# A change to a kernel

A Trainium2 kernel in raw Bass. Each change is traced through the code before it is run; then its result is given, and at the end why.

## The inputs

From the reference program:

~~~python
D_MODEL = 2048
BATCH = 1
SEQ = 256
DEPTH = 1
D_MIX = D_MODEL
D_SSM = D_MIX // 2
D_ATTN = D_MIX - D_SSM
HEAD_DIM = 64
N_HEADS = D_ATTN // HEAD_DIM
SSM_GROUP = 16
N_SSM_GROUPS = D_SSM // SSM_GROUP
SSM_STATE = 64
DILATIONS = ((128, 1), (512, 4), (2048, 16))
D_FF = ((8 * D_MODEL // 3 + 127) // 128) * 128
DT_MIN = 0.001
DT_MAX = 0.1
EPS = 1e-6
NEG_INF = -1e30
_first_inputs = first_inputs
_narrow_inputs = first_inputs
GRID_W = 64
CTX_LEN = 256
NH_A = 8
DK_A = 128
DV_A = 256
QK_A = NH_A * DK_A
V_A = NH_A * DV_A
CONV_W = 3
CHUNK = 64
M_INIT = -1e30
NH_B = 16
NKV_B = 4
HD_B = 128
Q_B = NH_B * HD_B
KV_B = NKV_B * HD_B
ROT_HALF = HD_B // 2
ROPE_THETA = 10000.0
Q_BLOCK = 128
ALPHA = (2 * DEPTH) ** 0.25
BETA = (8 * DEPTH) ** -0.25
KV_WIDTHS = (2 * QK_A, V_A, 4 * NH_A, KV_B, KV_B)
N_KV = 2 * QK_A + V_A + 4 * NH_A + 2 * KV_B
OUT_WIDTHS = (V_A, V_A, Q_B, Q_B, 2 * D_MODEL)
N_IN = N_KV + 2 * V_A + 2 * Q_B + 2 * D_MODEL
_drawn_inputs = setup_inputs
def setup_inputs(seed=0):
    out = dict(first_inputs(seed))
    for name, value in second_inputs(seed + 1).items():
        if name != "x":
            out[name + "_2"] = value
    return out
def setup_inputs(seed=0):
    import zlib
    import numpy as np
    out = dict(_drawn_inputs(seed))
    spreads = {}
    factors = {}
    for name, (base, spread) in spreads.items():
        noise = np.random.default_rng([zlib.crc32(name.encode()), seed]).standard_normal(out[name].shape)
        drawn = base * np.exp(spread * noise) if base else spread * noise
        out[name] = __import__('jax').numpy.asarray(drawn.astype(out[name].dtype))
    for name, factor in factors.items():
        out[name] = (out[name] * factor).astype(out[name].dtype)
    return out
~~~

## The kernel

This version passes the check below. Parts that the changes do not touch are left out, as marked.

~~~python
from contextlib import ExitStack
import numpy as np
import concourse.bass as bass
from concourse import mybir
F32 = mybir.dt.float32
F32R = mybir.dt.float32r
ALU = mybir.AluOpType
ACT = mybir.ActivationFunctionType
X_AXIS = mybir.AxisListType.X
P = 128
SEQ = 256
D = 2048
KT = D // P
D_FF = 5504
FT = D_FF // P
BLK = 512
# ... lines 17 to 22 left out
EPS = 1e-6
SLOTS = 4
LEAD = 4
BIG_NEG = -1e30
TWO_PI = 6.283185307179586
NH_A, DK_A, DV_A = 8, 128, 256
VA = DV_A + 1
NH_B, NKV_B, HD_B = 16, 4, 128
# ... lines 31 to 48 left out
AT = plan()
TOTAL_CHUNKS = AT["end"][0]
class Steps:
    def __init__(self, eng, sem):
        self.eng, self.sem, self.n = eng, sem, 0
    def did(self, ins):
        self.n += 1
        ins.then_inc(self.sem, 1)
        return self.n
    def settle(self):
        self.eng.wait_ge(self.sem, self.n)
def build(nc, A, out):
    ctx = ExitStack()
    with ctx:
        def sem(name):
            return ctx.enter_context(nc.semaphore(name))
        top = [16512]
        def at(name, shape, dt=F32, offset=None):
            size = 4 * int(np.prod(shape[1:]))
            if offset is None:
                offset = top[0]
                top[0] += -(-size // 32) * 32
            assert offset + size <= 229344, (name, offset, size)
            return nc.alloc_sbuf_tensor_at(name, shape, dt, offset=offset)
        class Region:
            def __init__(self, offset):
                self.o = offset
            def __call__(self, name, shape, dt=F32):
                t = at(name, shape, dt, offset=self.o)
                self.o += -(-4 * int(np.prod(shape[1:])) // 32) * 32
                return t
        resid = at("resid", [P, 2, D])
        act_hi = at("act_hi", [P, KT, SEQ], F32R)
        act_lo = at("act_lo", [P, KT, SEQ], F32R)
# ... lines 83 to 88 left out
        ident = at("ident_sb", [P, P])
        gains = at("gains_sb", [P, 4, KT])
        stat = at("stat", [P, 64])
        stage0_dscale = top[0]
        dscale = at("dscale", [P, 2, P])
        dscale_att = at("dscale_att", [P, 2, P])
        row_stats = at("row_stats", [P, 2, 4, 6])
        token_norm = at("token_norm", [P, 16])
        row_mv = token_norm[:, 0:4].rearrange("p (h v) -> p h v", h=2)
        norm_mean, norm_root, rstd, row_sq = (token_norm[:, 4 + 2 * n:6 + 2 * n] for n in range(4))
        c_pairs = at("c_pairs", [P, KT + 15, 2])
        pick = at("pick", [P, 2, 2])
        b_mod_col = at("b_mod_col", [P, 3 * KT])
        mod_col = at("mod_col", [P, 3 * KT, 2])
        eye32 = at("eye32", [P, 32])
        stage0 = top[0]
        r = Region(stage0)
        g_hi = r("g_hi", [P, FT, SEQ], F32R)
        g_lo = r("g_lo", [P, FT, SEQ], F32R)
        silu_gate = r("silu_gate", [P, 2, BLK])
# ... lines 109 to 114 stand in the diff
        w_raw_ready = [sem(f"w_raw_ready{s}") for s in range(SLOTS)]
        w_hi_done, w_lo_done, w_used = sem("w_hi_done"), sem("w_lo_done"), sem("w_used")
        fetched = [sem("fetched_a"), sem("fetched_b")]
        consts_ready = sem("consts_ready")
        x_ready = [sem(f"x_ready{q}") for q in range(4)]
        tt_turned, tt_hi, tt_lo, pst_evac = sem("tt_turned"), sem("tt_hi"), sem("tt_lo"), sem("pst_evac")
        cn_mean, cn_root, cn_rstd = sem("cn_mean"), sem("cn_root"), sem("cn_rstd")
# ... lines 122 to 129 left out
        cx_loaded, cx_ready, cx_turned, cx_hi, cx_lo = (
            sem("cx_" + n) for n in ("loaded", "ready", "turned", "hi", "lo"))
        steps = None
# ... lines 133 to 135 left out
        def load_chunk(sp, s, src, c=None):
# ... lines 137 to 140 left out
            sp.dma_start(view, src).then_inc(w_raw_ready[s % SLOTS], 16)
        def round_chunk(act, s, c=None, q=None):
# ... lines 143 to 146 left out
            if not isinstance(c, int) or c >= SLOTS:
                act.wait_ge(w_used, c - SLOTS + 1)
            act.activation(w_hi[:, s % SLOTS, :], w_raw[:, s % SLOTS, :], ACT.Copy).then_inc(w_hi_done, 1)
# ... lines 150 to 164 left out
        def block_product(pe, s0, c0, hi, lo, par, nch, pair, between=None, turning=None, n=BLK, halves=False):
            pe.wait_ge(fetched[par], pair + 1)
            for j in range(nch):
# ... lines 168 to 171 left out
                for kk in range(2):
# ... lines 173 to 175 left out
                    for h in range(2):
                        xh, xl = hi[:, k, h * P:(h + 1) * P], lo[:, k, h * P:(h + 1) * P]
# ... lines 178 to 181 left out
                    if halves and kk == 0:
                        between()
                mm.then_inc(w_used, 1)
                if between is not None:
# ... lines 186 to 198 stand in the diff
            for h in range(2):
                act.activation(junk[:, h, :], src[:, h, :], ACT.Square,
                               accum_out=stat[:, h:h + 1]).then_inc(nt_square, 1)
        def norm_root_act(act, name):
            act.wait_ge(nt_mean, turns[name][1] + 1)
            act.activation(stat[:, 4:6], stat[:, 2:4], ACT.Sqrt).then_inc(nt_root, 1)
        def norm_act(act, name, src, junk):
            norm_squares_act(act, src, junk)
            norm_root_act(act, name)
        def norm_mean_dve(dve, name, width=D):
            dve.wait_ge(nt_square, 2 * (turns[name][1] + 1))
            dve.tensor_scalar(stat[:, 2:4], stat[:, 0:2], 1.0 / width, EPS, ALU.mult, ALU.add).then_inc(nt_mean, 1)
        def norm_diag_dve(dve, name):
            dve.wait_ge(nt_root, turns[name][1] + 1)
            steps.did(dve.reciprocal(stat[:, 6:8], stat[:, 4:6]))
            steps.settle()
            for h in range(2):
                dve.tensor_scalar(dscale_of[name][:, h, :], ident[:], stat[:, 6 + h:7 + h], None,
                                  ALU.mult).then_inc(nt_diag, 1)
# ... lines 218 to 220 left out
        def turn_act(act, name, gain=None, dst=0, bias=None, tiles=None):
            t0, _, n, _ = turns[name]
            for k in tiles or range(n):
                act.wait_ge(nt_turned, t0 + k + 1)
                o, i = act_hi[:, dst + k, :], pst[:, (t0 + k) % 4, 0:SEQ]
                if bias is not None:
                    ins = act.activation(o, i, ACT.Identity, scale=gain[:, k:k + 1], bias=bias[:, k:k + 1])
                elif gain is not None:
                    ins = act.activation(o, i, ACT.Copy, scale=gain[:, k:k + 1])
                else:
                    ins = act.activation(o, i, ACT.Copy)
                ins.then_inc(nt_hi, 1)
        def turn_dve(dve, name, gain=None, dst=0, bias=None, tmp=None, tiles=None):
            t0, _, n, _ = turns[name]
            for k in tiles or range(n):
                dve.wait_ge(nt_hi, t0 + k + 1)
                o, i = act_lo[:, dst + k, :], pst[:, (t0 + k) % 4, 0:SEQ]
                hi = act_hi[:, dst + k, :].bitcast(F32)
                if bias is not None:
                    steps.did(dve.tensor_scalar(tmp[:, k % 2, :], i, gain[:, k:k + 1], bias[:, k:k + 1],
                                                ALU.mult, ALU.add))
                    steps.settle()
                    ins = dve.tensor_tensor(o, tmp[:, k % 2, :], hi, ALU.subtract)
                elif gain is not None:
                    ins = dve.scalar_tensor_tensor(out=o, in0=i, scalar=gain[:, k:k + 1], in1=hi,
                                                   op0=ALU.mult, op1=ALU.subtract)
                else:
                    ins = dve.tensor_tensor(o, i, hi, ALU.subtract)
                ins.then_inc(nt_lo, 1)
        class TurnedFirst:
            def __init__(self, pe, *parts, upto=None):
                self.pe, self.tiles, self.upto = pe, [], upto
                for name, src in parts:
                    t0, c0, n, normed = turns[name]
                    self.tiles += [(name, src, t0 + k, k, c0 if normed else None) for k in range(n)]
                self.t0, self.issued = self.tiles[0][2], 0
            def issue(self, upto):
                while self.issued < min(upto, len(self.tiles)):
                    name, src, t, k, c0 = self.tiles[self.issued]
                    self.issued += 1
                    if c0 is not None and k == 0:
                        self.pe.wait_ge(nt_diag, 2 * (c0 + 1))
                    if t >= 4:
                        self.pe.wait_ge(nt_lo, t - 3)
                    for h in range(2):
                        o, lhs = pst[:, t % 4, h * P:(h + 1) * P], src[:, h, k * P:(k + 1) * P]
                        if c0 is not None:
                            mm = self.pe.matmul(o, lhs, dscale_of[name][:, h, :], start=True, stop=True)
                        else:
                            mm = self.pe.transpose(o, lhs, ident[:])
                    mm.then_inc(nt_turned, 1)
            def before_chunk(self, j):
                self.issue(4 * j + 6 if self.upto is None else self.upto[j])
                self.pe.wait_ge(nt_lo, self.t0 + 2 * j + 2)
# ... lines 275 to 286 left out
        ROW_GAINS = (0, 1, 3)
        def rows_hi_act(act, use, p):
            act.wait_ge(tt_turned, ROW_PAIRS * use + p + 1)
            for i in range(2):
                k = 2 * p + i
                ins = act.activation(act_hi[:, k, :], rows_bank(use, p)[:, i * SEQ:(i + 1) * SEQ], ACT.Copy,
                                     scale=gains[:, ROW_GAINS[use], k:k + 1])
# ... lines 294 to 302 left out
        def rows_stats_dve(dve, q):
            for h in range(2):
                steps.did(dve.bn_stats(row_stats[:, h, q, :], resid[:, h, q * BLK:(q + 1) * BLK]))
        def rows_mean_dve(dve, use):
            steps.settle()
            for h in range(2):
                steps.did(dve.bn_aggr(row_mv[:, h, :], row_stats[:, h, :, :]))
            steps.settle()
            steps.did(dve.tensor_tensor(row_sq, row_mv[:, :, 0], row_mv[:, :, 0], ALU.mult))
            steps.settle()
            dve.scalar_tensor_tensor(out=norm_mean, in0=row_mv[:, :, 1], scalar=EPS, in1=row_sq,
                                     op0=ALU.add, op1=ALU.add).then_inc(cn_mean, 1)
# ... lines 315 to 320 left out
        class RowsFirst:
            def __init__(self, pe, use, loaded=None):
                self.pe, self.use, self.loaded = pe, use, loaded
            def before_chunk(self, j):
                for p in range(2 * j, 2 * j + 2) if j < 2 else (4, 5) if j == 2 else (6, 7) if j == 4 else ():
                    if self.loaded is not None and p % 2 == 0:
                        self.pe.wait_ge(self.loaded[p // 2], 16)
                    if p >= 4:
                        self.pe.wait_ge(tt_lo, ROW_PAIRS * self.use + p - 3)
                    rows_turn_pe(self.pe, self.use, p)
                self.pe.wait_ge(tt_lo, ROW_PAIRS * self.use + j + 1)
# ... lines 332 to 346 left out
        class RowsLast:
            def __init__(self, pe):
                self.pe = pe
            def before_chunk(self, j):
                if j in (1, 2):
                    self.pe.wait_ge(tt_lo, ROW_PAIRS + 4)
                    lam_b_turn_pe(self.pe, j - 1)
                if j == 2:
                    self.pe.wait_ge(pst_evac, 2)
                    for p in (6, 7):
                        rows_turn_pe(self.pe, 1, p)
                self.pe.wait_ge(tt_lo, ROW_PAIRS + max(j, 1) + 1)
# ... lines 359 to 378 left out
        NB = 11
# ... lines 380 to 438 left out
        def ffn_sp(sp, name, w_gate, w_up, w_down, between=None):
# ... lines 440 to 524 left out
                def between():
                    if done[0] in MOD_BEHIND:
                        mod_chunk_pe(pe, n_use, blk, done[1])
                        done[1] += 1
                    done[0] += 1
# ... lines 530 to 541 left out
        def down_evacuated(eng, q, p, n_use):
            if q % 2:
                eng.wait_ge(pst_evac, 2 * n_use + (q + 1) // 2)
            else:
                eng.wait_ge(fetched[q // 2], p + NB + 2)
# ... lines 547 to 550 left out
        def cx_turn_pe(pe, h, g, p0):
# ... lines 552 to 554 left out
            if n == 0:
                pe.wait_ge(fetched[0], p0 + NB + 2)
# ... lines 557 to 561 left out
            mm.then_inc(cx_turned, 1)
        def cx_evacuations(q, j):
            return [(q - 1, g) for g, at_ in enumerate(CX_TURN_AT[q]) if j == at_ + LEAD]
        def cx_step_act(act, q, j):
            if (q, j) in CX_ROOT:
                act.wait_ge(cn_mean, CX_ROOT.index((q, j)) + 4)
                act.activation(norm_root[:, 0:1], norm_mean[:, 0:1], ACT.Sqrt).then_inc(cn_root, 1)
            for h, g in cx_evacuations(q, j):
                if h == 0 and g == 0:
                    act.wait_ge(mod_done, 1)
                act.wait_ge(cx_turned, 4 * h + g + 1)
                for t in range(4):
                    k = 4 * g + t
                    ins = act.activation(act_hi[:, k, h * P:(h + 1) * P], acc[:, 0, g % 2, t * P:(t + 1) * P], ACT.Identity,
# ... lines 576 to 587 stand in the diff
                dve.wait_ge(cn_root, CX_NORM.index((q, j)) + 4)
                steps.did(dve.reciprocal(rstd[:, 0:1], norm_root[:, 0:1]))
                steps.settle()
                dve.tensor_scalar(ctx_nat[:], ctx_nat[:], row_mv[:, 0, 0:1], rstd[:, 0:1],
                                  ALU.subtract, ALU.mult).then_inc(cx_ready, 1)
            for h, g in cx_evacuations(q, j):
# ... lines 594 to 599 left out
                dve.tensor_tensor(act_lo[:, 4 * g:4 * g + 4, h * P:(h + 1) * P], ctx_tmp[:],
                                  act_hi[:, 4 * g:4 * g + 4, h * P:(h + 1) * P].bitcast(F32), ALU.subtract).then_inc(cx_lo, 1)
                dve.wait_ge(cx_lo, 4 * h + g + 1)
        def down_pe(pe, name, n_use, chained):
            s0, p0 = AT[name]
            s1 = s0 + 16 * NB
            pe.wait_ge(g_lo_done, NB * (n_use + 1))
            for q in range(4):
                if q % 2 == 0:
                    pe.wait_ge(fetched[q // 2], p0 + NB + 1)
                for j in range(DOWN_CHUNKS):
                    if q == 0 and j == TURN_AT:
                        turn_gated(pe, n_use, NB - 1, p0 + NB - 1)
                    if q == 0 and j == DOWN_CHUNKS - 2:
                        pe.wait_ge(g_lo_done, NB * (n_use + 1) + 1)
# ... lines 615 to 639 left out
                    mm.then_inc(w_used, 1)
# ... lines 641 to 704 left out
        def stream_pe(pe, name, between=None, turning=None, halves=False):
            nch = job(name)[2]
            def body(i, s, c, p):
                for m in range(2):
                    block_product(pe, s + nch * m, c + nch * m, act_hi, act_lo, m, nch, p, between,
                                  turning if isinstance(i, int) and i == 0 and m == 0 else None, halves=halves)
            pairs(pe, name, body, between is not None, 0 if turning is None else 1)
        def stream_split(eng, name, fetch=None, between=None, unrolled=False, after=None):
            nch = job(name)[2]
            def body(i, s, c, p):
                for m in range(2):
                    if after is not None:
                        for j in range(nch):
                            split_ahead(eng, s + nch * m, 2 * nch, None, nch, j + LEAD, j + LEAD + 1)
                            after(eng, nch * m + j + LEAD)
                    elif between is None:
                        split_ahead(eng, s + nch * m, 2 * nch, None if isinstance(i, int) else i, nch)
                    else:
                        for j in range(nch):
                            between()
                            split_ahead(eng, s + nch * m, 2 * nch, None, nch, j + LEAD, j + LEAD + 1)
                    if fetch is not None:
                        eng.wait_ge(w_used, c + nch * (m + 1))
                        fetch(m, i * 2 + m, p)
            pairs(eng, name, body, between is not None or unrolled)
        def spread(step, eng, steps, *names, skip=0, parts=1, early=None):
            chunks = sum(job(name)[2] * job(name)[3] for name in names) * parts - skip
            state = [-skip, 0]
            def between():
                if early is not None:
                    early(eng, state[0] + skip)
                state[0] += 1
                while state[1] < state[0] * steps // chunks:
                    step(eng, state[1])
                    state[1] += 1
            return between
# ... lines 741 to 743 left out
        att = q_nat
# ... lines 745 to 861 left out
        def attention1_step_act(act, s):
            n = s - 1
            if 0 <= n < N_HEADS1:
# ... lines 865 to 867 left out
                for h, (a, b) in enumerate(((0, P), (P, 3 * P))):
                    ins = act.activation(probs[:, n % 2, a:b], scores[:, n % 2, a:b], ACT.Exp,
                                         bias=row_max[:, 2 * n + h:2 * n + h + 1],
                                         accum_out=row_sum[:, 2 * n + h:2 * n + h + 1])
# ... lines 872 to 915 left out
        def ssm_params_pool(pool, steps):
            M, A_, S = ALU.mult, ALU.add, ALU.subtract
# ... lines 918 to 1090 left out
        def ssm_tables_pool(pool, steps):
            M, A_, S = ALU.mult, ALU.add, ALU.subtract
# ... lines 1093 to 1098 left out
            while w < FRAME:
# ... lines 1100 to 1104 left out
                tmp = turn_tmp[:, :, 0:w]
# ... lines 1106 to 1167 left out
        class InputTurns:
            def __init__(self, pe):
                self.pe = pe
            def before_chunk(self, j):
                if 1 <= j <= 4:
                    turn_qku_pe(self.pe, j - 1, j, "w_qkv")
# ... lines 1174 to 1189 left out
        def ssm_step_dve(dve, i):
            M, A_, S = ALU.mult, ALU.add, ALU.subtract
# ... lines 1192 to 1216 left out
        def ssm_steps_pool(pool, steps):
            M, A_, S = ALU.mult, ALU.add, ALU.subtract
# ... lines 1219 to 1255 left out
            def between():
                for _ in range(ATT1_PER_CHUNK):
                    step(eng, state[0])
                    state[0] += 1
# ... lines 1260 to 1297 left out
                    turn(eng, "att", gains[:, 2, 8:16], dst=8, tiles=left.pop(0))
# ... lines 1299 to 1304 left out
        def glu_sigmoid_act(act):
            for m in range(2):
                act.wait_ge(fetched[m], AT["w_out"][1] + 1)
# ... lines 1308 to 1335 left out
        keys_t, vals = r("keys_t", [P, NKV_B, 2 * SEQ]), r("vals", [P, 4, NKV_B * HD_B])
# ... lines 1337 to 1340 left out
        area3 = r.o
        ha = r("ha", [P, 2, D])
        area4 = r.o
        va = r("va", [P, 2, NH_A, VA])
        area5 = r.o
# ... lines 1346 to 1354 stand in the diff
        turn_tmp2 = at("turn_tmp2", [P, 2, SEQ], offset=r.o)
        kw = r("kw", [P, 2, 2, P])
        hn0 = r("hn0", [P, 3, 2 * NKV_B])
        assert r.o <= top2
        r = Region(area5)
        kb_nat = r("kb_nat", [P, 2, NKV_B * HD_B])
        conv_acc_x = at("conv_acc_x", [P, 4, SEQ], offset=r.o)
        rows_of = (rows_c, at("rows_x", [NH_A, 2, 4, SEQ], offset=r.o))
# ... lines 1363 to 1376 left out
        probs2 = at("probs2", [P, 2, BLK], offset=area5)
        probs2_t = at("probs2_t", [P, 2, BLK], offset=area5 + 4 * 2 * NKV_B * HD_B)
        gate_row, ln_w_row = at("gate_row", [P, D], offset=stage0), at("ln_w_row", [P, D], offset=stage0 + 4 * D)
        r = Region(area3)
# ... lines 1381 to 1388 stand in the diff
        cv_turned, cv_acc, cv_silu = sem("cv_turned"), sem("cv_acc"), sem("cv_silu")
        ones_set = sem("ones_set")
        ks_turned, ks_scaled, ks_prod, ks_done = (sem("ks_" + n) for n in ("turned", "scaled", "prod", "done"))
        ml_s, ml_m, ml_copy, ml_a, ml_mask, ml_exp, ml_ws, ml_num, ml_out = (
            sem("ml_" + n) for n in ("s", "m", "copy", "a", "mask", "exp", "ws", "num", "out"))
        hn_sq, hn_ms, hn_root, hn_turnable, hn_turned, hn_stored = (
            sem("hn_" + n) for n in ("sq", "ms", "root", "turnable", "turned", "stored"))
        gate_ready = sem("gate_ready")
        q_scaled, q_gained = sem("q_scaled"), sem("q_gained")
        a2_scores, a2_max, a2_probs, a2_turned, a2_out, a2_fetched = (
            sem("a2_" + n) for n in ("scores", "max", "probs", "turned", "out", "fetched"))
        a2_copied = sem("a2_copied")
        gr_diag, gr_row, gr_done = sem("gr_diag"), sem("gr_row"), sem("gr_done")
# ... lines 1402 to 1458 stand in the diff
                for k in range(KT):
                    xh, xl = act_hi[:, k, h * P:(h + 1) * P], act_lo[:, k, h * P:(h + 1) * P]
                    o, w = pst[:, 0, h * 64:(h + 1) * 64], gate_w_parts[:, k, :, :].rearrange("p a c -> p (a c)")
                    pe.matmul(o, xh, w, start=k == 0, stop=False)
                    mm = pe.matmul(o, xl, w, start=False, stop=k == KT - 1)
# ... lines 1464 to 1482 left out
        def gates_act_log(act, n_use):
# ... lines 1484 to 1486 left out
            act.activation(gate_tmp[:], gate_tmp[:], ACT.Exp, scale=-1.0).then_inc(gt_ln, 1)
            act.wait_ge(gt_ln, 3 * n_use + 2)
            act.activation(gate_tmp[:], gate_tmp[:], ACT.Ln, bias=1.0).then_inc(gt_ln, 1)
# ... lines 1490 to 1497 left out
        def gates_dve_pre(dve, n_use):
# ... lines 1499 to 1502 left out
            dve.tensor_tensor(gate_pre[:], gate_pre[:], by_part[:, 1], A_).then_inc(gt_pre, 1)
        def gates_dve_log(dve, n_use):
            dve.wait_ge(gt_ln, 3 * n_use + 3)
            dve.wait_ge(gt_pre, n_use + 1)
            dve.scalar_tensor_tensor(out=gate_log[:], in0=gate_pre[:], scalar=0.0, in1=gate_tmp[:],
                                     op0=ALU.min, op1=S_).then_inc(gt_log, 1)
# ... lines 1509 to 1554 left out
        def conv_step_pe(pe, use, g):
# ... lines 1556 to 1558 left out
            src = (ck_nat, qk_nat)[use]
# ... lines 1560 to 1586 left out
        def conv_step_act(act, use, g):
            act.wait_ge(cv_acc, 2 * use + g + 1)
            dst = (ck_t, ck_t, q_c, k_c)[2 * use + g // 2][:, 4 * (g % 2):4 * (g % 2) + 4, :]
# ... lines 1590 to 1608 left out
        def state_step_act(act, s):
            if s < NH_A:
# ... lines 1611 to 1613 left out
                for d in range(2):
                    for h in range(2):
                        ins = act.activation(kw[:, d, h, :], pst[:, s % 2, h * P:(h + 1) * P], ACT.Copy,
                                             scale=w_col[:, h, d, s:s + 1])
# ... lines 1618 to 1622 left out
        CTX_STEPS = 2 + NH_A + 1 + 3
        CTX_TURN = 2 + NH_A + 1
        def ctx_step_pe(pe, s):
# ... lines 1626 to 1637 left out
        def ctx_step_act(act, s):
# ... lines 1639 to 1648 left out
        def ctx_step_dve(dve, s):
# ... lines 1650 to 1735 left out
        def mlstm_step_act(act, s):
            if s < NU:
# ... lines 1738 to 1745 left out
                act.activation(q_in[:, s % 2, :], m_bc[:, s % 2, 0:SEQ], ACT.Exp, scale=-1.0,
                               bias=m_bc[:, s % 2, SEQ:SEQ + 1]).then_inc(ml_a, 1)
# ... lines 1748 to 1754 left out
            if s >= 5 and s % 2 == 1:
                head = (s - 5) // 2
                act.wait_ge(ml_out, 2 * head + 2)
                for h in range(2):
                    act.activation(squares[:], ha[:, h, head * DV_A:(head + 1) * DV_A], ACT.Square,
                                   accum_out=stat[:, 20 + 8 * h + head:21 + 8 * h + head]).then_inc(hr_sq, 1)
# ... lines 1761 to 1814 left out
        def gated_dve(dve, dst, base, kind=None):
# ... lines 1816 to 1832 left out
        def qk_norm(use):
            src, gain, n = ((ckb_nat, k_gain, NKV_B), (kb_nat, k_gain, NKV_B), (qb_nat, q_gain, NH_B))[use]
# ... lines 1835 to 1839 left out
        def q_squares_act(act, h, n0):
            act.wait_ge(fetched[0], AT["x_z"][1] + 1)
            act.wait_ge(fetched[1], AT["x_z"][1] + 1)
            for n in range(n0, n0 + 8):
# ... lines 1844 to 1846 left out
                act.activation(q_squares[:, n % 2, :], qb_nat[:, h, n * HD_B:(n + 1) * HD_B], ACT.Square,
                               accum_out=hn[:, 0, c:c + 1]).then_inc(hn_sq, 1)
        def qk_part_dve(dve, use, h, part):
            src, gain, n, dst, hs = qk_norm(use)
# ... lines 1851 to 1900 left out
        def qk_turn_pe(pe, use, b):
            dst = qk_norm(use)[3]
# ... lines 1903 to 1980 left out
        def attention2_step_act(act, s):
            u = s - 1
            if 0 <= u < NQ:
# ... lines 1984 to 1986 left out
                act.activation(probs2[:, u % 2, :], pst[:, u % 2, :], ACT.Exp, scale=SCALE_B,
                               bias=row2[:, 0, u:u + 1], accum_out=row2[:, 1, u:u + 1]).then_inc(a2_probs, 1)
# ... lines 1989 to 1994 left out
        def attention2_step_dve(dve, s):
            u = s - 4
            if 0 <= u < NQ:
# ... lines 1998 to 2001 left out
                dve.tensor_scalar(ob[:, h, head * HD_B:(head + 1) * HD_B], pst[:, 3, 0:HD_B],
                                  row2[:, 2, u:u + 1], None, M_).then_inc(a2_fetched, 1)
            if s < NQ:
# ... lines 2005 to 2007 left out
                dve.tensor_scalar(row2[:, 0, s:s + 1], row2[:, 2, s:s + 1], -SCALE_B, None, M_).then_inc(a2_max, 1)
# ... lines 2009 to 2012 left out
        def ba_fetch(dve):
            def fetch(m, blk, p):
                o = sg_a[:, :, bass.ds(blk * BLK, BLK)]
                dve.tensor_tensor(o, o, acc[:, m, :, :], M_).then_inc(fetched[m], 1)
            return fetch
        bb_prod = sem("bb_prod")
        def bb_fetch(dve):
            def fetch(m, blk, p):
                o, g = (x[:, :, bass.ds(blk * BLK, BLK)] for x in (sg_a, sg_b))
                dve.tensor_tensor(g, g, acc[:, m, :, :], M_).then_inc(bb_prod, 1)
                dve.wait_ge(bb_prod, blk + 1)
                dve.tensor_tensor(o, o, g, A_).then_inc(fetched[m], 1)
# ... lines 2025 to 2046 left out
        def wo_fetch(dve):
            def fetch(m, blk, p):
                t = sg_b[:, :, bass.ds(blk * BLK, BLK)]
                o = resid[:, :, bass.ds(blk * BLK, BLK)]
                g = gate_row[:, bass.ds(blk * BLK, BLK)].unsqueeze(1).broadcast_to([P, 2, BLK])
                dve.tensor_tensor(t, acc[:, m, :, :], g, M_).then_inc(bb_prod, 1)
                dve.wait_ge(bb_prod, blk + 5)
                dve.scalar_tensor_tensor(out=o, in0=o, scalar=ALPHA, in1=t, op0=M_, op1=A_).then_inc(fetched[m], 1)
                dve.wait_ge(fetched[m], p + 2)
# ... lines 2056 to 2062 stand in the diff
            steps.settle()
            for h in range(2):
                steps.did(dve.bn_aggr(row_mv[:, h, :], row_stats[:, h, :, :]))
            steps.settle()
            dve.tensor_scalar(norm_mean, row_mv[:, :, 1], EPS, None, A_).then_inc(cn_mean, 1)
            dve.wait_ge(ln_loaded, 32)
            for n, (h, cs) in enumerate(END_PARTS):
                o = resid[:, h, cs]
# ... lines 2071 to 2077 stand in the diff
                                         op0=M_, op1=A_).then_inc(end_done, 1)
        B2_LOADS = ((gate_w[:], "gate_w"), (conv_w[:], "conv_w"),
                    (conv_b[:], "conv_b"), (mh_col[:], "mh_col"), (rope[:], "rope"))
        B2_ROWS = ((b_if_row[:], "b_if_2"), (q_gain[:], "q_norm_w_2"), (k_gain[:], "k_norm_w_2"))
        N_B2 = len(B2_LOADS) + len(B2_ROWS)
        block = ctx.enter_context(nc.Block())
        @block.sync
        def _(sp):
            sp.dma_start(ident[:], A["ident"]).then_inc(consts_ready, 16)
# ... lines 2087 to 2101 left out
            for n, (h, cs) in enumerate(END_PARTS):
                sp.wait_ge(end_done, n + 1)
                sp.dma_start(out.rearrange("(h p) d -> p h d", p=P)[:, h, cs], resid[:, h, cs]).then_inc(out_done, 16)
            sp.wait_ge(out_done, 64)
        @block.scalar
        def _(act):
# ... lines 2108 to 2117 left out
            act.wait_ge(w_used, AT["glu"][0])
# ... lines 2119 to 2129 left out
            act.wait_ge(w_used, AT["w_out"][0])
# ... lines 2131 to 2134 left out
            turn_act(act, "att", gains[:, 2, 8:16], dst=8, tiles=(0, 1))
# ... lines 2136 to 2142 left out
            act.activation(gate_w_hi, gate_w[:], ACT.Copy).then_inc(gw_hi, 1)
            def store(place):
                def fetch(m, blk, p):
                    act.activation(place(blk), acc[:, m, :, :], ACT.Copy).then_inc(fetched[m], 1)
                return fetch
            def store_values(dst):
                def fetch(m, blk, p):
                    act.activation(dst[:, :, bass.ds(blk * 2, 2), 0:DV_A],
                                   acc[:, m, :, :].rearrange("p h (n v) -> p h n v", v=DV_A), ACT.Copy).then_inc(fetched[m], 1)
                return fetch
# ... lines 2153 to 2162 stand in the diff
            stream_split(act, "x_kv", store(lambda blk: vals[:, 2:4, :] if blk else kb_nat[:]), between)
            stream_split(act, "x_o", gated_act(act, ACT.Sigmoid, 0), between)
            head_norm_act(act)
            stream_split(act, "x_q", store(lambda blk: qb_nat[:, :, bass.ds(blk * BLK, BLK)]))
            stream_split(act, "x_z", gated_act(act, ACT.Silu, 4), spread(xz_step_act, act, XZ_STEPS, "x_z"))
            stream_split(act, "x_ga", sg_fetch(act, sg_a), spread(attention2_step_act, act, ATT2_STEPS, "x_ga"))
            stream_split(act, "x_zb", gated_act(act, ACT.Silu, 8))
            stream_split(act, "x_gb", sg_fetch(act, sg_b))
            turn_act(act, "ha", mh_col)
# ... lines 2172 to 2178 left out
        def _(dve):
            nonlocal steps
            steps = Steps(dve, dve_steps)
            dve.sem_inc(fetched[0], 1)
            dve.sem_inc(fetched[1], 1)
            dve.sem_inc(g_lo_done, 1)
            dve.sem_inc(mod_copied, 1)
# ... lines 2186 to 2189 left out
            dve.memset(c_pairs[:, KT:, :], 0.0).then_inc(c_silu, 1)
# ... lines 2191 to 2213 left out
            turn_dve(dve, "att", gains[:, 2, 8:16], dst=8, tiles=(0, 1))
# ... lines 2215 to 2217 left out
            ffn_dve(dve, "ffn2", 1)
            down_dve(dve, "ffn2", 1, False)
            dve.wait_ge(gw_hi, 1)
            dve.tensor_tensor(gate_w_lo, gate_w[:], gate_w_hi.bitcast(F32), ALU.subtract).then_inc(gw_lo, 1)
            stream_split(dve, "ctx_k", between=spread(ck_step_dve, dve, CK_STEPS, "ctx_k"))
            dve.memset(va[:, :, :, DV_A:VA], 1.0)
            dve.memset(ones_row[:], 1.0).then_inc(ones_set, 1)
# ... lines 2225 to 2232 stand in the diff
            stream_split(dve, "x_o", gated_dve(dve, ha, 0, "o"), between)
            head_norm_dve(dve)
            stream_split(dve, "x_q")
            stream_split(dve, "x_z", gated_dve(dve, ha, 4, "z"), spread(xz_step_dve, dve, XZ_STEPS, "x_z"))
            stream_split(dve, "x_ga", between=spread(attention2_step_dve, dve, ATT2_STEPS, "x_ga"))
            stream_split(dve, "x_zb", gated_dve(dve, ob, 8))
            stream_split(dve, "x_gb")
            turn_dve(dve, "ha", mh_col)
# ... lines 2241 to 2247 left out
        def _(pe):
# ... lines 2249 to 2257 left out
            for m in range(2):
                pe.wait_ge(fetched[m], AT["w_out"][1] + 1)
            stream_pe(pe, "w_out", turning=TurnedFirst(pe, ("ssm", ssm_y), ("att", att),
                                                       upto=(6, 8, 8, 12, 14, 16, 16, 16)))
            for m in range(2):
                pe.wait_ge(fetched[m], AT["ffn2"][1] + 1)
            ffn_pe(pe, "ffn2", 1, RowsFirst(pe, 2))
            down_pe(pe, "ffn2", 1, False)
            pe.wait_ge(pst_evac, 4)
            pe.wait_ge(cx_lo, 8)
# ... lines 2268 to 2276 stand in the diff
            stream_pe(pe, "x_v", between=spread(xv_step_pe, pe, XV_STEPS, "x_v"))
            between = spread(mlstm_step_pe, pe, MLSTM_STEPS, "x_kv", "x_o")
            stream_pe(pe, "x_kv", between=between)
            stream_pe(pe, "x_o", between=between)
            stream_pe(pe, "x_q")
            stream_pe(pe, "x_z", between=spread(xz_step_pe, pe, XZ_STEPS, "x_z"))
            stream_pe(pe, "x_ga", between=spread(attention2_step_pe, pe, ATT2_STEPS, "x_ga"))
            stream_pe(pe, "x_zb")
# ... lines 2285 to 2287 left out
            for m in range(2):
                pe.wait_ge(fetched[m], AT["wo"][1] + 1)
# ... lines 2290 to 2292 left out
        def _(pool):
            steps = Steps(pool, pool_steps)
            pool.wait_ge(w_used, 8)
            for dst, name in ((pr(LDT), "ssm_log_dt"), (pr(LR), "ssm_a_re"), (pr(LI), "ssm_a_im")):
                pool.dma_start(dst, A[name]).then_inc(ssm_consts, 16)
# ... lines 2298 to 2300 left out
            pool.wait_ge(w_used, AT["w_u"][0])
            for dst, name in ((b_re[:], "ssm_b_re"), (b_im[:], "ssm_b_im")):
                pool.dma_start(dst, A[name]).then_inc(b_ready, 16)
# ... lines 2304 to 2308 left out
            for dst, name in B2_LOADS:
                pool.dma_start(dst, A[name]).then_inc(b2_consts, 16)
            for dst, name in B2_ROWS:
                pool.dma_start(dst, A[name].partition_broadcast(P)).then_inc(b2_consts, 16)
            pool.wait_ge(w_used, AT["ffn2"][0])
            mod_loads_pool(pool, "ffn2")
            for h in range(2):
                if h:
                    pool.wait_ge(cx_turned, 4)
# ... lines 2318 to 2324 stand in the diff
            for h in range(2):
                q_gain_pool(pool, h)
            pool.wait_ge(nt_turned, turns["ha"][0] + 16)
            pool.dma_start(ln_w_row[:], A["ln_w_2"].partition_broadcast(P)).then_inc(ln_loaded, 16)
# ... lines 2329 to 2398 left out
~~~

## The check

Each version is built for the chip and then run in the instruction-level simulator with its race detector on. The run must end, and the outputs must be finite and agree with the reference within bounds. A version can fail by a data race, a semaphore race, a deadlock, NaN or inf, wrong values, a read of memory that it has not written, or a refusal by the build. The simulator fills memory that was never written with NaN and refuses most reads of bytes that still belong to an earlier tile.

## Change 1, to the kernel above

~~~diff
--- before.py
+++ after.py
@@ -109,6 +109,8 @@
         gated = r("gated", [P, 2, BLK])
         ctx_nat = at("ctx_nat", [P, D], offset=r.o - 4 * 4 * BLK)
         ctx_tmp = at("ctx_tmp", [P, 4, P], offset=stage0_dscale)
+        cx_stats = at("cx_stats", [P, 4, 6], offset=stage0_dscale)
+        fin_row = at("fin_row", [P, D], offset=r.o - 4 * 4 * BLK)
         top_ffn = r.o
         acc = ctx.enter_context(nc.psum_tensor("acc", [P, 2, 2, BLK], F32))
         pst = ctx.enter_context(nc.psum_tensor("pst", [P, 4, BLK], F32))
@@ -186,13 +188,13 @@
                     between()
         turns = {}
         turn_count = [0, 0, 0]
-        dscale_of = {name: dscale for name in ("ssm", "u_x")}
+        dscale_of = {"ssm": dscale}
         dscale_of["att"] = dscale_att
         def plan_turn(name, n, normed):
             turns[name] = (turn_count[0], turn_count[1], n, normed)
             turn_count[0] += n
             turn_count[1] += int(normed)
-        for name, n, normed in (("ssm", 8, True), ("att", 8, True), ("u_x", 16, True),
+        for name, n, normed in (("ssm", 8, True), ("att", 8, True),
                                 ("ha", 16, False), ("ob", 16, False), ("merge", 16, False)):
             plan_turn(name, n, normed)
         def norm_squares_act(act, src, junk):
@@ -576,12 +578,15 @@
                                          scale=mod_col[:, KT + k, 1:2], bias=mod_col[:, k, 1:2])
                 ins.then_inc(cx_hi, 1)
         def cx_step_dve(dve, q, j):
+            if q and j == LEAD + 1:
+                dve.wait_ge(*((pst_evac, 3 + q // 2) if q % 2 == 0 else (fetched[q // 2], AT["ffn2"][1] + NB + 2)))
+                rows_stats_dve(dve, q - 1)
             if (q, j) in CX_STATS:
                 dve.wait_ge(cx_loaded, 16 * (CX_STATS.index((q, j)) + 1))
                 for b in range(4):
-                    steps.did(dve.bn_stats(row_stats[:, 0, b, :], ctx_nat[:, b * BLK:(b + 1) * BLK]))
-                steps.settle()
-                steps.did(dve.bn_aggr(row_mv[:, 0, :], row_stats[:, 0, :, :]))
+                    steps.did(dve.bn_stats(cx_stats[:, b, :], ctx_nat[:, b * BLK:(b + 1) * BLK]))
+                steps.settle()
+                steps.did(dve.bn_aggr(row_mv[:, 0, :], cx_stats[:]))
                 steps.settle()
                 dve.tensor_scalar(norm_mean[:, 0:1], row_mv[:, 0, 1:2], EPS, None, ALU.add).then_inc(cn_mean, 1)
             if (q, j) in CX_NORM:
@@ -1346,9 +1351,8 @@
         r = Region(area1)
         ck_nat, ckb_nat, conv_acc_c = r("ck_nat", [P, 2, HALF]), r("ckb_nat", [P, 2, BLK]), r("conv_acc_c", [P, 4, SEQ])
         assert r.o <= area2
-        cen, qk_nat = at("cen", [P, 2, D], offset=area3), at("qk_nat", [P, 2, D], offset=area3)
-        fin_row = at("fin_row", [P, D], offset=area5)
-        ha_squares = at("ha_squares", [P, 2, D], offset=area4)
+        cen, qk_nat = at("cen", [P, 2, D], offset=stage0), at("qk_nat", [P, 2, D], offset=area3)
+        ux_t = at("ux_t", [P, KT, SEQ], offset=area3)
         r = Region(area5)
         ck_t = r("ck_t", [P, NH_A, SEQ])
         rows_c = at("rows_c", [NH_A, 2, 4, SEQ], offset=area5)
@@ -1381,8 +1385,7 @@
         ln_b_row, diag_g, ones_full = r("ln_b_row", [P, D]), r("diag_g", [P, 4, P]), r("ones_full", [P, P])
         b2_consts, fin_loaded, mask_loaded, ln_loaded = (
             sem(n) for n in ("b2_consts", "fin_loaded", "mask_loaded", "ln_loaded"))
-        cen_sum, x1_half = sem("cen_sum"), sem("x1_half")
-        cen_done, fin_sq, fin_ms, fin_root, x1_done = (sem(n) for n in ("cen_done", "fin_sq", "fin_ms", "fin_root", "x1_done"))
+        ux_ready, ux_turned, ux_stored, ux_hi, ux_lo = (sem("ux_" + n) for n in ("ready", "turned", "stored", "hi", "lo"))
         gw_hi, gw_lo = sem("gw_hi"), sem("gw_lo")
         gt_prod, gt_pre, gt_ln, gt_log, gt_rows, gt_exp_in, gt_exp, gt_w, gt_cols, gt_done = (
             sem("gt_" + n) for n in ("prod", "pre", "ln", "log", "rows", "exp_in", "exp", "w", "cols", "done"))
@@ -1402,57 +1405,87 @@
         end_done = sem("end_done")
         hr_sq, hr_ms, hr_root = (sem("hr_" + n) for n in ("sq", "ms", "root"))
         M_, A_, S_ = ALU.mult, ALU.add, ALU.subtract
-        def row_sums_act(act, src, junk):
-            for h in range(2):
-                act.activation(junk[:, h, :], src[:, h, :], ACT.Copy, accum_out=stat[:, 8 + h:9 + h]).then_inc(cen_sum, 1)
-        def centre_dve(dve, use, dst, src):
-            dve.wait_ge(cen_sum, 2 * use + 2)
-            steps.did(dve.tensor_scalar(stat[:, 10:12], stat[:, 8:10], 1.0 / D, None, M_))
-            steps.settle()
-            for h in range(2):
-                dve.tensor_scalar(dst[:, h, :], src[:, h, :], stat[:, 10 + h:11 + h], None, S_).then_inc(cen_done, 1)
-        CK_STEPS = 11
+        CK_STEPS = 8
         def ck_step_act(act, s):
+            if s in (1, 5):
+                act.wait_ge(cn_mean, 6 + s // 4)
+                act.activation(norm_root, norm_mean, ACT.Sqrt).then_inc(cn_root, 1)
+        def ck_step_dve(dve, s):
             if s == 0:
-                for m in range(2):
-                    act.wait_ge(fetched[m], AT["ctx_k"][1] + 1)
-                act.wait_ge(pst_evac, 4)
+                dve.wait_ge(pst_evac, 4)
+                rows_stats_dve(dve, 3)
+                rows_mean_dve(dve, 3)
+            elif s == 2:
+                dve.wait_ge(cn_root, 6)
+                steps.did(dve.reciprocal(rstd, norm_root))
+                steps.settle()
+                dve.wait_ge(fin_loaded, 16)
+            if s in (2, 3):
+                h = s - 2
+                steps.did(dve.scalar_tensor_tensor(out=resid[:, h, :], in0=resid[:, h, :], scalar=rstd[:, h:h + 1],
+                                                   in1=fin_row[:], op0=M_, op1=M_))
+                steps.settle()
+                for b in range(4):
+                    steps.did(dve.bn_stats(row_stats[:, h, b, :], resid[:, h, b * BLK:(b + 1) * BLK]))
+            if s == 4:
+                steps.settle()
                 for h in range(2):
-                    ins = act.activation(cen[:, h, :], resid[:, h, :], ACT.Square, accum_out=stat[:, 12 + h:13 + h])
-                ins.then_inc(fin_sq, 1)
-            elif s == 2:
-                act.wait_ge(fin_ms, 1)
-                act.activation(stat[:, 16:18], stat[:, 14:16], ACT.Sqrt).then_inc(fin_root, 1)
-            elif s == 5:
-                act.wait_ge(x1_done, 1)
-                row_sums_act(act, resid, cen)
-            elif s == 7:
-                act.wait_ge(cen_done, 2)
-                norm_squares_act(act, cen, ha_squares)
-            elif s == 9:
-                norm_root_act(act, "u_x")
-        def ck_step_dve(dve, s):
-            if s == 1:
-                dve.wait_ge(fin_sq, 1)
-                dve.tensor_scalar(stat[:, 14:16], stat[:, 12:14], 1.0 / D, EPS, M_, A_).then_inc(fin_ms, 1)
-            elif s == 3:
-                dve.wait_ge(fin_root, 1)
-                steps.did(dve.reciprocal(stat[:, 18:20], stat[:, 16:18]))
-                steps.settle()
-                dve.wait_ge(fin_loaded, 16)
-            if s in (3, 4):
-                h = s - 3
-                dve.scalar_tensor_tensor(out=resid[:, h, :], in0=resid[:, h, :], scalar=stat[:, 18 + h:19 + h],
-                                         in1=fin_row[:], op0=M_, op1=M_).then_inc(x1_half, 1)
-            if s == 4:
-                dve.wait_ge(x1_half, 2)
-                dve.sem_inc(x1_done, 1)
+                    steps.did(dve.bn_aggr(row_mv[:, h, :], row_stats[:, h, :, :]))
+                steps.settle()
+                dve.tensor_scalar(norm_mean, row_mv[:, :, 1], EPS, None, A_).then_inc(cn_mean, 1)
             elif s == 6:
-                centre_dve(dve, 0, cen, resid)
-            elif s == 8:
-                norm_mean_dve(dve, "u_x")
-            elif s == 10:
-                norm_diag_dve(dve, "u_x")
+                dve.wait_ge(cn_root, 7)
+                steps.did(dve.reciprocal(rstd, norm_root))
+                steps.settle()
+            if s in (6, 7):
+                h = s - 6
+                dve.tensor_scalar(cen[:, h, :], resid[:, h, :], row_mv[:, h, 0:1], rstd[:, h:h + 1], S_, M_).then_inc(ux_ready, 1)
+        UX_PAIRS = KT // 2
+        class UxTurns:
+            def __init__(self, pe):
+                self.pe, self.p = pe, 0
+            def __call__(self):
+                p, pe = self.p, self.pe
+                self.p += 1
+                if p >= UX_PAIRS:
+                    return
+                if p == 0:
+                    pe.wait_ge(ux_ready, 2)
+                    pe.wait_ge(gt_done, 1)
+                if p >= 4:
+                    pe.wait_ge(ux_stored, p - 3)
+                for t in range(2):
+                    for h in range(2):
+                        mm = pe.transpose(pst[:, p % 4, t * SEQ + h * P:t * SEQ + (h + 1) * P],
+                                          cen[:, h, (2 * p + t) * P:(2 * p + t + 1) * P], ident[:])
+                mm.then_inc(ux_turned, 1)
+        def ux_store_act(act):
+            n = [0]
+            def between():
+                p = n[0] - 2
+                n[0] += 1
+                if not 0 <= p < UX_PAIRS:
+                    return
+                act.wait_ge(ux_turned, p + 1)
+                for t in range(2):
+                    k = 2 * p + t
+                    ins = act.activation(ux_t[:, k, :], pst[:, p % 4, t * SEQ:(t + 1) * SEQ], ACT.Identity,
+                                         scale=mod_col[:, KT + k, 0:1], bias=mod_col[:, k, 0:1])
+                ins.then_inc(ux_stored, 1)
+            return between
+        def ux_hi_act(act, p):
+            if p < UX_PAIRS:
+                act.activation(act_hi[:, 2 * p:2 * p + 2, :], ux_t[:, 2 * p:2 * p + 2, :], ACT.Copy).then_inc(ux_hi, 1)
+        def ux_lo_dve(dve, p):
+            if p < UX_PAIRS:
+                dve.wait_ge(ux_hi, p + 1)
+                dve.tensor_tensor(act_lo[:, 2 * p:2 * p + 2, :], ux_t[:, 2 * p:2 * p + 2, :],
+                                  act_hi[:, 2 * p:2 * p + 2, :].bitcast(F32), S_).then_inc(ux_lo, 1)
+        class UxSplit:
+            def __init__(self, pe):
+                self.pe = pe
+            def before_chunk(self, j):
+                self.pe.wait_ge(ux_lo, j + 1)
         def gates_pe_product(pe, n_use):
             pe.wait_ge(gw_lo, 1)
             for h in range(2):
@@ -2056,7 +2089,7 @@
                 rows_stats_dve(dve, blk)
             return fetch
         def end_act(act):
-            act.wait_ge(cn_mean, 6)
+            act.wait_ge(cn_mean, 8)
             act.activation(norm_root, norm_mean, ACT.Sqrt).then_inc(cn_root, 1)
         END_PARTS = tuple((h, slice(c * HALF, (c + 1) * HALF)) for h in range(2) for c in range(2))
         def end_dve(dve):
@@ -2071,7 +2104,7 @@
                 steps.did(dve.scalar_tensor_tensor(out=o, in0=o, scalar=row_mv[:, h, 0:1], in1=ln_w_row[:, cs],
                                                    op0=S_, op1=M_))
                 if n == 0:
-                    dve.wait_ge(cn_root, 6)
+                    dve.wait_ge(cn_root, 8)
                     steps.did(dve.reciprocal(rstd, norm_root))
                 steps.settle()
                 dve.scalar_tensor_tensor(out=o, in0=o, scalar=rstd[:, h:h + 1], in1=ln_b_row[:, cs],
@@ -2153,10 +2186,13 @@
             stream_split(act, "ctx_k", store(lambda blk: ck_nat[:, :, blk * BLK:(blk + 1) * BLK]),
                          spread(ck_step_act, act, CK_STEPS, "ctx_k"))
             stream_split(act, "ctx_v", store_values(va), spread(cv_step_act, act, XV_STEPS, "ctx_v"))
-            stream_split(act, "ctx_kv", store(lambda blk: vals[:, 0:2, :] if blk else ckb_nat[:]))
-            turn_act(act, "u_x", mod_col[:, KT:2 * KT, 0], bias=mod_col[:, 0:KT, 0])
+            stream_split(act, "ctx_kv", store(lambda blk: vals[:, 0:2, :] if blk else ckb_nat[:]), ux_store_act(act))
+            act.wait_ge(w_used, AT["x_qk"][0])
+            act.wait_ge(ux_stored, UX_PAIRS)
+            for p in range(LEAD):
+                ux_hi_act(act, p)
             stream_split(act, "x_qk", store(lambda blk: qk_nat[:, :, blk * BLK:(blk + 1) * BLK]),
-                         spread(ctx_step_act, act, CTX_STEPS, "x_qk", skip=8))
+                         spread(ctx_step_act, act, CTX_STEPS, "x_qk", skip=8, early=lambda act, n: ux_hi_act(act, n + LEAD)))
             act.wait_ge(ks_prod, NH_A)
             stream_split(act, "x_v", store_values(va), spread(xv_step_act, act, XV_STEPS, "x_v"))
             between = spread(mlstm_step_act, act, MLSTM_STEPS, "x_kv", "x_o")
@@ -2225,8 +2261,10 @@
             dve.wait_ge(ones_set, 1)
             stream_split(dve, "ctx_v", between=spread(cv_step_dve, dve, XV_STEPS, "ctx_v"))
             stream_split(dve, "ctx_kv")
-            turn_dve(dve, "u_x", mod_col[:, KT:2 * KT, 0], bias=mod_col[:, 0:KT, 0], tmp=turn_tmp2)
-            stream_split(dve, "x_qk", between=spread(ctx_step_dve, dve, CTX_STEPS, "x_qk", skip=8))
+            for p in range(LEAD):
+                ux_lo_dve(dve, p)
+            stream_split(dve, "x_qk", between=spread(ctx_step_dve, dve, CTX_STEPS, "x_qk", skip=8,
+                                                     early=lambda dve, n: ux_lo_dve(dve, n + LEAD)))
             stream_split(dve, "x_v", between=spread(xv_step_dve, dve, XV_STEPS, "x_v"))
             between = spread(mlstm_step_dve, dve, MLSTM_STEPS, "x_kv", "x_o")
             stream_split(dve, "x_kv", between=between)
@@ -2268,9 +2306,9 @@
             stream_pe(pe, "ctx_k")
             gates_pe_product(pe, 0)
             stream_pe(pe, "ctx_v", spread(cv_step_pe, pe, XV_STEPS, "ctx_v"))
-            stream_pe(pe, "ctx_kv")
-            pe.wait_ge(gt_done, 1)
-            stream_pe(pe, "x_qk", spread(ctx_step_pe, pe, CTX_STEPS, "x_qk", skip=8), TurnedFirst(pe, ("u_x", cen)))
+            stream_pe(pe, "ctx_kv", UxTurns(pe))
+            pe.wait_ge(ux_stored, UX_PAIRS)
+            stream_pe(pe, "x_qk", spread(ctx_step_pe, pe, CTX_STEPS, "x_qk", skip=8), UxSplit(pe))
             pe.wait_ge(gt_pre, 2)
             for m in range(2):
                 pe.wait_ge(fetched[m], AT["x_v"][1] + 1)
@@ -2318,7 +2356,7 @@
                 else:
                     pool.wait_ge(g_turned, 2 * NB)
                 pool.dma_start(ctx_nat[:], A["ctx_2"].rearrange("(h p) d -> p h d", p=P)[:, h, :]).then_inc(cx_loaded, 16)
-            pool.wait_ge(w_used, AT["ctx_k"][0])
+            pool.wait_ge(cx_turned, 8)
             pool.dma_start(fin_row[:], A["final_norm"].partition_broadcast(P)).then_inc(fin_loaded, 16)
             pool.wait_ge(gt_prod, 2)
             pool.dma_start(neg_mask[:], A["neg_mask"]).then_inc(mask_loaded, 16)
~~~

### Trace

1. Hunks in diff order.
- Buffers: `cx_stats` (96 B) joins `ctx_tmp` at `stage0_dscale`; `fin_row` (8192 B) moves onto `ctx_nat`.
- Turn plan: `u_x` leaves `turns` and `dscale_of`.
- `cx_step_dve`: new waits on `pst_evac` or `fetched`, then `rows_stats_dve(dve, q - 1)`; the context statistics use `cx_stats`.
- `cen` moves to `stage0`; `ux_t` (16 KiB) is added at `area3`; `ha_squares` goes.
- Semaphores: the `cen_*`, `fin_*` and `x1_*` names go, except `fin_loaded`; `ux_ready`, `ux_turned`, `ux_stored`, `ux_hi`, `ux_lo` arrive.
- `ck_step_act` and `ck_step_dve` are rewritten with 8 steps; `UxTurns`, `ux_store_act`, `ux_hi_act`, `ux_lo_dve`, `UxSplit` are added, using all four `pst` banks.
- `end_act` and `end_dve`: counts go from 6 to 8.
- The ACT, DVE and PE streams for `ctx_kv` and `x_qk` are rewired; the Pool load of `fin_row` waits on `cx_turned` 8.

2. `cx_stats` against `ctx_tmp`: can the two overlap in time? `bn_stats` writes go through `steps.did`, and `steps.settle()` precedes and follows `bn_aggr`, so the reads end before anything later on DVE. The last printed reader of `ctx_tmp` is the `act_lo` subtraction, followed by `dve.wait_ge(cx_lo, 4 * h + g + 1)`. Both uses sit on DVE with waits between. A separate buffer is needed because `row_stats` now gathers residual statistics during the same down product. This place closes.

3. `fin_row` on `ctx_nat`: both span 2048 * 4 = 8192 B. Pool waits `cx_turned` 8, that is four groups for each of two halves, so PE has finished its transposes of both halves before the DMA writes. `ck_step_dve` waits `fin_loaded` 16 before reading. The other tenants of those bytes in block 2 depend on left-out region lines.

4. The new wait in `cx_step_dve`: `if q and j == LEAD + 1:` is reached at j = 5 for q = 1, 2, 3. Each trip must wait for quarter q - 1 to be evacuated into `resid`, since `rows_stats_dve(dve, q - 1)` reads `resid[:, h, (q-1)*BLK:q*BLK]`. The kernel's own statement of that condition is `down_evacuated`: for odd quarters `eng.wait_ge(pst_evac, 2 * n_use + (q + 1) // 2)`, for even ones `eng.wait_ge(fetched[q // 2], p + NB + 2)`. For ffn2, `n_use` is 1.
- q = 1 needs quarter 0: `fetched[0]` at p0 + NB + 2. The new line gives `fetched[1 // 2]` = `fetched[0]` with that value. It agrees.
- q = 2 needs quarter 1: `pst_evac` at 2 + (1 + 1)//2 = 3. The new line gives `3 + q // 2` = 3 + 1 = 4. It disagrees.
- q = 3 needs quarter 2: `fetched[1]` at p0 + NB + 2. The new line gives `fetched[3 // 2]` = `fetched[1]`. It agrees.

5. What does `pst_evac` 4 mean? By the same formula quarter 3 of ffn2 brings 2 + (3 + 1)//2 = 4. The other users agree: `RowsLast` waits `pst_evac` 2 after the first feed-forward, PE waits `pst_evac` 4 after `down_pe(pe, "ffn2", 1, False)`, and the new `ck_step_dve` waits 4 before `rows_stats_dve(dve, 3)`, the last quarter. So 4 is the end of quarter 3, while DVE demands it at chunk 5 of quarter 2.

6. Could the count reach 4 while DVE stands there? Quarter 3 cannot be evacuated before PE multiplies its chunks; `down_pe` runs `for q in range(4)` over `DOWN_CHUNKS` in order. Each chunk needs a low part of its weights (`w_lo_done`), produced a few chunks ahead (`LEAD` = 4) by DVE in its split. The down loops on DVE and the split body are left out, but the other DVE streams show the form: `split_ahead(..., j + LEAD, j + LEAD + 1)` for each j. At q = 2, j = 5, DVE has at most the splits up to about chunk 5 of quarter 2. With four slots, `act.wait_ge(w_used, c - SLOTS + 1)` also keeps the rounding from running further ahead. PE runs those few chunks and then waits for a low part that DVE would issue after its blocked wait. DVE waits for quarter 3, PE waits for DVE. VectorE's queue is strictly FIFO by the Trainium skill's page on TensorE, so no later DVE instruction passes the wait. The cycle does not depend on timing.

7. Could an increment from elsewhere lift the count? Printed increments of DVE start-up are `fetched`, `g_lo_done`, `mod_copied` and `c_silu`; a few start-up lines are left out. An initial extra unit on `pst_evac` would make `down_evacuated` pass one evacuation early, and that formula belongs to a version that passes. The count at that point is therefore 3.

8. Remaining places, briefly. `cn_mean`: three from the row norms, two from the context halves (indices +4 give 4 and 5), then 6 and 7 in `ck_step_dve`, 8 at the end. `ck_step_act` waits 6 + 1//4 = 6 and 6 + 5//4 = 7, and `end_act` waits 8. These agree.

9. `UxTurns`: pair p writes bank p % 4, columns t * 256 + h * 128, at most 512 fp32, one bank. From p = 4 it waits `ux_stored` p - 3, so pair 0 is stored before pair 4 overwrites bank 0. ACT stores pair p at call p + 2, and PE turns it after chunk p; p = 7 falls at call 9 of 16. No cycle appears. Readers of `pst` from the convolution steps are left out; `gt_done` 1 is the only printed guard beside `ux_ready`.

10. `ux_t` and `qk_nat` both lie at `area3`. `qk_nat` block 0 is stored after all eight chunks of the first x_qk block; chunk 7 waited `ux_lo` 8, and so all DVE and ACT reads of `ux_t` are over. `ux_hi` for pairs 0 to 3 is issued after `w_used` reaches `AT["x_qk"][0]`, so the old `act_hi` is no longer read. Pairs 4 to 7 come at early calls 0 to 3. This closes.

11. Weighing. The wait of `pst_evac` 4 at q = 2, j = 5 is met on every schedule, during the second down product and before any of the `ux` work runs. Unseen region overlaps and convolution reads come later and are only possible. The forecast is that DVE and PE wait on each other for ever in quarter 2 of the ffn2 down product.

Verdict before the run: it deadlocks (chance of passing: 5 in 100).

### Result

The version deadlocked.

~~~text
DeadlockException: Deadlock detected!
simulate(): machine quiescent with 48 timeline(s) still parked — deadlock:
  core 0 I-17242: parked on SemWait { wait: SyncWait { sync_type: semaphore, id: 145, ant_name: Some("cx_lo"), wait_mode: sem_ge_imm, wait_value: Some(5), wait_reg: None }, receive_overhead_ns: 29 }
  core 0 I-17261: p
~~~

## Why change 1 failed

Another version passed the same check. Against the failing version:

~~~diff
--- before.py
+++ after.py
@@ -579,7 +579,7 @@
                 ins.then_inc(cx_hi, 1)
         def cx_step_dve(dve, q, j):
             if q and j == LEAD + 1:
-                dve.wait_ge(*((pst_evac, 3 + q // 2) if q % 2 == 0 else (fetched[q // 2], AT["ffn2"][1] + NB + 2)))
+                dve.wait_ge(*((pst_evac, 2 + q // 2) if q % 2 == 0 else (fetched[q // 2], AT["ffn2"][1] + NB + 2)))
                 rows_stats_dve(dve, q - 1)
             if (q, j) in CX_STATS:
                 dve.wait_ge(cx_loaded, 16 * (CX_STATS.index((q, j)) + 1))
~~~

The deadlock comes from `dve.wait_ge(*((pst_evac, 3 + q // 2) ...` in `cx_step_dve`. At q = 2, j = `LEAD + 1` = 5 it demands `pst_evac` 4. The kernel's own rule, in code, is `down_evacuated`: for an odd quarter `2 * n_use + (q + 1) // 2`. With `n_use` 1, quarter 1, whose columns `rows_stats_dve(dve, q - 1)` reads, needs 3; quarter 3 needs 4. DVE therefore waits, inside quarter 2, for the end of quarter 3.

Quarter 3 needs DVE work queued behind that wait, and VectorE's queue is strictly FIFO by the Trainium skill's TensorE page. The message prints `cx_lo` with `wait_value: Some(5)`. `4 * h + g + 1` equals 5 for h = 1, g = 0, which `cx_evacuations` places at q = 2 because it returns `q - 1`. DVE issues that increment, so a wait for 5 parked there fits a DVE stuck in quarter 2. The message does not say which engine is parked, and it is cut off; the pairing with `pst_evac` is likely.

`2 + q // 2` gives 3 at q = 2, which quarter 1 reaches, and still guards the read, so it cures the fault. A chip would hang too: an unsatisfiable semaphore wait is one of the hang causes on the skill's debugging page (not run).

The trace in hindsight. The forecast was right. Steps 4 and 5 decided it: 3 + 2 // 2 = 4 against the needed 2 + (1 + 1) // 2 = 3. Step 6 rests on left-out down loops for its chunk 5 and takes the low weight parts as the blocked work; the message instead prints a wait on `cx_lo` 5, which is also DVE's increment in quarter 2, so the cycle stands. Step 7 infers from the passing formula that no left-out start-up line adds a unit, and the repair agrees. Doubts about `stage0` tenants and `pst` readers in steps 3 and 9 lie in left-out lines; the passing version ran with those lines unchanged, which settles them for the simulator only.

To carry over. When statistics or another reader are moved earlier behind a counting semaphore, recompute each wait from the kernel's own formula for the quarter actually read, and check that its last needed increment does not depend on work queued behind that wait.
